# A change to a kernel

A Trainium2 kernel in raw Bass. Each change is traced through the code before it is run; then its result is given, and at the end why.

## The inputs

From the reference program:

~~~python
D_MODEL = 1024
BATCH = 1
SEQ = 512
DEPTH = 2
N_EVEN = (DEPTH + 1) // 2
N_ODD = DEPTH // 2
ALPHA = (2 * DEPTH) ** 0.25
BETA = (8 * DEPTH) ** -0.25
LN_EPS = 1e-5
MLSTM_HEADS = 4
RET_HEADS = 4
HEAD_DIM = D_MODEL // 8
MLSTM_W = MLSTM_HEADS * HEAD_DIM
RET_W = RET_HEADS * HEAD_DIM
CHUNK = 128
CONV_WIDTH = 4
IN0_SPLITS = (MLSTM_W, 2 * MLSTM_W, 3 * MLSTM_W, 4 * MLSTM_W,
              4 * MLSTM_W + MLSTM_HEADS, 4 * MLSTM_W + 2 * MLSTM_HEADS,
              4 * MLSTM_W + 2 * MLSTM_HEADS + RET_W,
              4 * MLSTM_W + 2 * MLSTM_HEADS + 2 * RET_W,
              4 * MLSTM_W + 2 * MLSTM_HEADS + 3 * RET_W)
IN0_COLS = 4 * MLSTM_W + 2 * MLSTM_HEADS + 4 * RET_W
DIL_HEADS = 8
DIL_DH = D_MODEL // 16
DIL_W = DIL_HEADS * DIL_DH
DIL_CONFIGS = ((128, 1), (512, 4), (2048, 16))
IN1_COLS = len(DIL_CONFIGS) * 3 * DIL_W
N_EXPERTS = 32
N_GROUPS = 4
EXPERTS_PER_GROUP = N_EXPERTS // N_GROUPS
TOP_K = 2
D_EXPERT = D_MODEL // 4
MOE_BLOCK = 128
def setup_inputs(seed: int = 0) -> dict:
    key = jax.random.key(seed)
    ks = jax.random.split(key, 18)
    f32 = jnp.float32
    def nrm(k, shape, scale):
        return jax.random.normal(k, shape, f32) * scale
    return {
        "x": nrm(ks[0], (BATCH, SEQ, D_MODEL), 1.0),
        "w_in_even": nrm(ks[1], (N_EVEN, D_MODEL, IN0_COLS), D_MODEL ** -0.5),
        "i_bias": nrm(ks[2], (N_EVEN, MLSTM_HEADS), 0.1),
        "f_bias": jnp.linspace(3.0, 6.0, MLSTM_HEADS)[None] + nrm(ks[3], (N_EVEN, MLSTM_HEADS), 0.1),
        "conv_w": nrm(ks[4], (N_EVEN, CONV_WIDTH, 2 * MLSTM_W), CONV_WIDTH ** -0.5),
        "conv_b": nrm(ks[5], (N_EVEN, 2 * MLSTM_W), 0.02),
        "mlstm_norm_g": 1.0 + nrm(ks[6], (N_EVEN, MLSTM_W), 0.02),
        "ret_norm_g": 1.0 + nrm(ks[7], (N_EVEN, RET_W), 0.02),
        "w_out_even": nrm(ks[8], (N_EVEN, MLSTM_W + RET_W, D_MODEL), (MLSTM_W + RET_W) ** -0.5 * BETA),
        "w_in_odd": nrm(ks[9], (N_ODD, D_MODEL, IN1_COLS), D_MODEL ** -0.5),
        "w_out_odd": nrm(ks[10], (N_ODD, DIL_W, D_MODEL), DIL_W ** -0.5 * BETA),
        "router_w": nrm(ks[11], (D_MODEL, N_EXPERTS), D_MODEL ** -0.5),
        "router_bias": nrm(ks[12], (N_EXPERTS,), 0.01),
        "w_gate": nrm(ks[13], (DEPTH, N_EXPERTS, D_MODEL, D_EXPERT), D_MODEL ** -0.5),
        "w_up": nrm(ks[14], (DEPTH, N_EXPERTS, D_MODEL, D_EXPERT), D_MODEL ** -0.5),
        "w_down": nrm(ks[15], (DEPTH, N_EXPERTS, D_EXPERT, D_MODEL), D_EXPERT ** -0.5 * BETA),
        "ln_g": 1.0 + nrm(ks[16], (DEPTH, 2, D_MODEL), 0.02),
        "ln_b": nrm(ks[17], (DEPTH, 2, D_MODEL), 0.02),
    }
def setup_inputs(seed=0):
    import zlib
    import numpy as np
    out = dict(_drawn_inputs(seed))
    spreads = {}
    factors = {'i_bias': 200.0, 'conv_b': 3.12, 'ret_norm_g': 3.468}
    for name, (base, spread) in spreads.items():
        noise = np.random.default_rng([zlib.crc32(name.encode()), seed]).standard_normal(out[name].shape)
        drawn = base * np.exp(spread * noise) if base else spread * noise
        out[name] = __import__('jax').numpy.asarray(drawn.astype(out[name].dtype))
    for name, factor in factors.items():
        out[name] = (out[name] * factor).astype(out[name].dtype)
    return out
~~~

## The kernel

This version passes the check below. Parts that the changes do not touch are left out, as marked.

~~~python
import concourse.bass as bass
from concourse import mybir
from contextlib import ExitStack, contextmanager
class Count:
    def __init__(self, eng, name="count"):
        self.eng, self.reg = eng, eng.alloc_register(name)
    def wait(self, sem, value, met):
        self.eng.reg_mov(self.reg, value)
        value = self.eng.snap(self.reg)
        self.eng.wait_ge(met, 1)
        self.eng.wait_ge(sem, value)
class Order:
    def __init__(self, eng, sem, count=None):
        self.eng, self.sem, self.n, self.loop = eng, sem, 0, None
        self.count = count or Count(eng)
    def __call__(self, ins, plain=False):
# ... lines 17 to 21 left out
        else:
            self.eng.wait_ge(self.sem, value)
# ... lines 24 to 30 left out
def trunk(nc, x, w_in_even, i_bias, f_bias, conv_w, conv_b, mlstm_norm_g, ret_norm_g, w_out_even,
# ... lines 32 to 36 left out
    P = 128
    T, D = x.shape[1], x.shape[2]
    NT, KT = T // P, D // P
    HD = D // 8
    NH = 4
    VW = HD + 1
    DH = D // 16
# ... lines 44 to 46 left out
    NFIX = 10
    TRIP = 6
# ... lines 49 to 54 left out
    C = 512
# ... lines 56 to 62 left out
    with ctx:
        KB = 1024
        BASE = 20 * KB
        class Zone:
            def __init__(self, start, size):
                self.at, self.end = start, start + size
            def take(self, name, shape, dt):
                n = 1
                for s in shape[1:]:
                    n *= s
                n *= 2 if dt == bf16 else 4
                t = nc.alloc_sbuf_tensor_at(name, shape, dt, offset=self.at)
                self.at += (n + 31) // 32 * 32
                assert self.at <= self.end, name
                return t
        low = Zone(BASE - 4 * KB, KB)
        dst_hi = low.take("dst_hi", [P, 2, NT], f32)
        dst_lo = low.take("dst_lo", [P, 2, NT], f32)
# ... lines 81 to 86 stand in the diff
        dist = const.take("dist", [P, T], f32)
        mask = const.take("mask", [P, P], f32)
        near0 = const.take("near0", [P, 256], f32)
        before = const.take("before", [P, P], bf16)
        ones_bf = const.take("ones_bf", [P, P], bf16)
        rw = const.take("rw", [P, KT, E], f32)
# ... lines 93 to 102 left out
        rwg1 = Zone(const.at + KB, KB).take("rwg1", [P, KT, E], f32)
# ... lines 104 to 114 left out
        lngb = const.take("lngb", [P, 2, D], f32)
        stat = const.take("stat", [P, 8, 6], f32)
        mv = const.take("mv", [P, 8, 2], f32)
        rstd = low.take("rstd", [P, 16], f32)
        nmr = low.take("nmr", [P, 16], f32)
# ... lines 120 to 128 left out
        xt_hi = z.take("xt_hi", [P, KT, T], f32r)
        xt_lo = z.take("xt_lo", [P, KT, T], f32r)
        R = BASE + 66 * KB
        z = Zone(R, 48 * KB)
        raw = [z.take(f"raw{i}", [P, 4, C], f32) for i in range(2)]
        wh = [z.take(f"wh{i}", [P, 4, C], f32r) for i in range(2)]
        wl = [z.take(f"wl{i}", [P, 4, C], f32r) for i in range(2)]
# ... lines 136 to 143 left out
        pads = Zone(z.at, 8 * KB)
        wif_hi = pads.take("wif_hi", [P, KT, P], f32r)
        wif_lo = pads.take("wif_lo", [P, KT, P], f32r)
# ... lines 147 to 152 left out
        gn = z.take("gn", [P, 2, NH * HD], f32)
        hm = z.take("hm", [P, NT, HD], f32)
        mvr = z.take("mvr", [P, 4 * NT, 2], f32)
# ... lines 156 to 161 stand in the diff
        pts[1].append(Zone(z.at, 8 * KB).take("pts10", [P, NT * T], f32))
# ... lines 163 to 168 stand in the diff
        quarter = pz.take("quarter", [P, 224], i32)
        rest = pz.take("rest", [P, 224], f32)
        jfloat = pz.take("jfloat", [P, 224], f32)
# ... lines 172 to 175 left out
        for i, at in enumerate((34, 82, 130)):
            z = Zone(BASE + at * KB, 48 * KB)
            wgu.append(z.take(f"wgu{i}", [P, 2, 2, KT, F], f32))
            wd.append(z.take(f"wd{i}", [P, 2, 2, D], f32))
        z = Zone(BASE + 130 * KB, 32 * KB)
        y2 = [z.take(f"y2{i}", [P, 2 * D], f32) for i in range(NT)]
        A = BASE + 178 * KB
        ht = Zone(A, 16 * KB).take("ht", [P, KT, T], f32)
        z = Zone(A, 16 * KB)
        xg = [z.take(f"xg{i}", [P, D], f32) for i in range(3)]
# ... lines 186 to 213 left out
        ga = z.take("ga", [P, 2, NT], f32)
# ... lines 215 to 242 left out
        bank = [ctx.enter_context(nc.psum_tensor(f"bank{i}", [P, 512], f32)) for i in range(8)]
        y_rows = [nc.dram_tensor(f"y_rows{i}", [2 * T, D], f32).ap() for i in range(2)]
        h_rows = [nc.dram_tensor(f"h_rows{i}", [T, D], f32).ap() for i in range(2)]
        def sem(name):
            return ctx.enter_context(nc.semaphore(name))
# ... lines 248 to 254 left out
        ln_in = sem("ln_in")
        consts = sem("consts_ready")
        xt_ps, xt_h, xt_l = sem("xt_in_psum"), sem("xt_hi_ready"), sem("xt_lo_ready")
        raw_in = [sem("raw_in0"), sem("raw_in1")]
        w_hi, w_lo = sem("w_hi_ready"), sem("w_lo_ready")
        unit_done = sem("unit_done")
# ... lines 261 to 266 left out
        bank_done = sem("even_bank_done")
# ... lines 268 to 270 left out
        s_ready, d_ready, pt_ready, o_ready = (sem(s) for s in
            ("scores_ready", "decay_ready", "weights_ready", "heads_out_ready"))
# ... lines 273 to 278 stand in the diff
            ("router_xt_in_psum", "logits_in_psum", "turned_affinities_ready", "affinities_in_psum"))
        oh_ready, cnt_ps, blk_ready, ab_ready, tb_ps, tb_ready = (sem(s) for s in
# ... lines 281 to 285 left out
        (xg_tr, xgt_a, xgt_d, gu_done, sg_ready, hh_ready, ht_tr, ht_sb, dn_done, ya_ready,
# ... lines 287 to 291 left out
        y2_in = [sem(f"y2_in{t}") for t in range(NT)]
# ... lines 293 to 299 left out
        h_scaled = sem("h_scaled")
        xe, xo = w_in_even[0], w_in_odd[0]
        woe, woo = w_out_even[0], w_out_odd[0]
        U_WOUT, U_ODD, U_WOUT2 = 16, 20, 38
        def unit_src(w, row0, col):
# ... lines 305 to 313 stand in the diff
            return bank[7][:, t * VW:(t + 1) * VW] if t < 3 else bank[6][:, 256:256 + VW]
        ODD = ((0, 0), (1, 0), (2, 0), (None, 0), (None, None), (0, 1), (1, 1), (2, 1), (None, 1))
        def loads_of(u):
            c = (u - U_ODD) // 2
# ... lines 318 to 322 left out
        CHUNK_COL = (0, C, 3 * C, 2 * C, IN_QR, IN_QR + C, IN_QR + 2 * C, IN_QR + 3 * C)
        block = ctx.enter_context(nc.Block())
        @block.sync
        def _(sp):
            for t in range(NT):
                sp.dma_start(h[:, t, :], x[0, t * P:(t + 1) * P, :]).then_inc(x_in[t], 16)
            def load_unit(u, slot, w, row0, col):
                sp.wait_ge(w_lo, u + 1)
                sp.dma_start(raw[slot][:, :, :], unit_src(w, row0, col)).then_inc(raw_in[slot], 16)
            def load_ln(n):
                if n % 2:
                    sp.wait_ge(h_scaled, n // 2 + 1)
                else:
                    sp.wait_ge(tb_ready, n // 2 + 1)
                for i, w in enumerate((ln_g, ln_b)):
                    sp.dma_start(lngb[:, i, :], w[n // 2, n % 2:n % 2 + 1, :].to_broadcast([P, D]))\
                      .then_inc(ln_in, 16)
            def load_gate_up(l, s, experts):
                for b, e in enumerate(experts):
                    for i, w in enumerate((w_gate, w_up)):
                        sp.dma_start(wgu[s][:, b, i, :, :].rearrange("p k f -> p (k f)"),
                                     w[l][ds(e, 1)].rearrange("a (p k) f -> p (a k f)", p=P)).then_inc(wgu_in[l][s], 16)
            def load_down(l, s, experts):
                for b, e in enumerate(experts):
                    sp.dma_start(wd[s][:, b, :, :].rearrange("p k n -> p (k n)"),
                                 w_down[l][ds(e, 1)].rearrange("a (p k) n -> p (a k n)", p=P)).then_inc(wd_in[l][s], 16)
            def load_pair(l, s, experts, q=None):
                if q is not None:
                    sp.wait_ge(gu_done[l], q - 2)
                load_gate_up(l, s, experts)
# ... lines 353 to 358 stand in the diff
                    load_gate_up(l, q % 3, (2 * q, 2 * q + 1))
                    if q == NFIX - 1:
                        load_ln(2 * l + 1)
                sp.wait_ge(blk_ready, l + 1)
                iters = sp.value_load(ni[0:1, 0:1], min_val=1, max_val=3)
                with sp.Fori(0, iters) as it:
                    for j in range(TRIP):
# ... lines 366 to 371 stand in the diff
                    sp.dma_start(y2[t][:, :], y_rows[l][2 * t * P:2 * (t + 1) * P, :]
                                 .rearrange("(p c) d -> p (c d)", c=2)).then_inc(y2_in[t], 16)
            for u in range(2 * 8):
                load_unit(u, u % 2, xe, u % 2 * 4 * P, slice(CHUNK_COL[u // 2], CHUNK_COL[u // 2] + C))
            for u in range(4):
                half, c = u // 2, u % 2
                if u == 3:
                    sp.wait_ge(o_ready, 8)
                    for t in range(NT):
                        sp.dma_start(h[:, t, :], x[0, t * P:(t + 1) * P, :]).then_inc(x_in[t], 16)
                load_unit(U_WOUT + u, c, woe, half * 4 * P, slice(c * C, (c + 1) * C))
            sp.wait_ge(unit_done, U_WOUT + 2)
            load_gate_up(0, 0, (0, 1))
            sp.wait_ge(w_lo, U_ODD + 2)
            load_down(0, 0, (0, 1))
            sp.wait_ge(unit_done, U_ODD + 2)
            load_pair(0, 1, (2, 3))
            load_pair(0, 2, (4, 5))
# ... lines 390 to 407 stand in the diff
            load_gate_up(1, 0, (0, 1))
            sp.wait_ge(w_lo, U_WOUT2 + 2 + 2)
            load_down(1, 0, (0, 1))
            sp.wait_ge(yl, 4)
            load_pair(1, 2, (4, 5))
            sp.wait_ge(unit_done, U_WOUT2 + 2 + 2)
            load_pair(1, 1, (2, 3))
            load_ln(2)
# ... lines 416 to 422 stand in the diff
        def _(pool):
            link = Order(pool, pool_o)
# ... lines 425 to 428 left out
            link(pool.memset(ident[:, :], 0.0))
            pool.affine_select(out=ident[:, :], in_=ident[:, :], compare_op=ALU.not_equal, fill=1.0,
# ... lines 431 to 463 left out
            pool.dma_start(gb[32:36, :], f_bias.rearrange("a h -> h a")).then_inc(gb_in, 16)
            pool.dma_start(rw[:, :, :], router_w.rearrange("(p k) e -> p k e", p=P)).then_inc(rw_in, 16)
# ... lines 466 to 471 stand in the diff
            pool.dma_start(gn[:, 1, :], ret_norm_g.to_broadcast([P, NH * HD])).then_inc(gn_in, 16)
            for n in range(NH):
# ... lines 474 to 480 left out
            def dispatch(l):
                def scatter(par, at):
                    pool.indirect_dma_start(
                        out=y_rows[l], out_offset=bass.IndirectOffsetOnAxis(ap=at, axis=0),
                        in_=yt[par][:, :], in_offset=None,
                        bounds_check=2 * T - 1, oob_is_err=False).then_inc(y_out[l][par], 16)
                def gather(s, at):
# ... lines 488 to 507 left out
                iters = pool.value_load(ni[0:1, 0:1], min_val=1, max_val=3)
                with pool.Fori(0, iters) as it, moved.rolled(it, 2 * TRIP, 0):
                    for j in range(TRIP):
                        q, s, par = TRIP * it + (NFIX + j), (NFIX + j) % 3, (NFIX + j) % 2
# ... lines 512 to 516 left out
                        link.count.wait(y_out[l][par], (TRIP // 2 * 16) * it + 16 * ((NFIX + j) // 2), consts)
# ... lines 518 to 521 left out
                for s in range(3):
                    link.count.wait(xg_in[l][s], (TRIP // 3 * 16) * iters + 16 * ((NFIX + 5 - s) // 3), consts)
                for par in range(2):
# ... lines 525 to 532 stand in the diff
            pool.iota(jdiff[:, :], pattern=[[-1, 224]], base=224, channel_multiplier=1).then_inc(near_ready, 1)
            dispatch(1)
        @block.scalar
        def _(act):
            link = Order(act, act_o)
            def split_xt(base, tiles):
                for k in tiles:
                    act.wait_ge(xt_ps, base + k + 1)
                    act.activation(xt_hi[:, k, :], bank[k][:, :], ACT.Copy).then_inc(xt_h, 1)
# ... lines 542 to 548 stand in the diff
            act.wait_ge(gate_in, 16)
            act.wait_ge(gate_zero, 1)
            act.activation(wif_hi[:, :, 0:4], wif[:, :, 0:4], ACT.Copy)
            act.activation(wif_hi[:, :, 32:36], wif[:, :, 4:8], ACT.Copy).then_inc(gate_hi, 1)
            def bank_ready(c, i):
                if i < 3:
                    act.wait_ge(bank_done, 3 * c + i + 1)
                else:
                    act.wait_ge(unit_done, 2 * c + 4)
# ... lines 558 to 589 left out
            def y_turned(n):
                act.wait_ge(xt_ps, KT + n + 1)
                dst = (yrt_hi if n >= NH else ymt_hi)[:, n % NH, :]
                act.activation(dst, bank[4 + n % NH][:, :], ACT.Copy).then_inc(xt_h, 1)
# ... lines 594 to 598 left out
            act.activation(ex[:, :], ex[:, :], ACT.Ln, bias=one[0:4, 0:1]).then_inc(gate_ln, 1)
# ... lines 600 to 648 left out
            def router(l):
                def normalise(t):
                    act.wait_ge(stat_ready, 2 * l + (1 if t < 3 else 2))
                    act.activation(h[:, t, :], h[:, t, :], ACT.Identity, scale=rstd[:, t:t + 1],
                                   bias=nmr[:, 8 + t:9 + t]).then_inc(n_ready, 1)
                    act.wait_ge(n_ready, NT * l + t + 1)
                    act.dma_start(h_rows[l][t * P:(t + 1) * P, :], h[:, t, :]).then_inc(rows_out, 16)
                def keep_turned(t):
                    act.wait_ge(rt_ps, NT * l + t + 1)
                    act.activation(ht[:, 0:4, t * P:(t + 1) * P], bank[t][:, :].rearrange("p (k t) -> p k t", t=P),
                                   ACT.Copy).then_inc(rt_a, 1)
# ... lines 660 to 667 left out
                act.activation(afft[:, :], bank[0][:, 0:P], ACT.Sigmoid, bias=bwc[:, l:l + 1]).then_inc(afft_ready, 1)
            def experts(l):
                def keep_rows(q):
# ... lines 671 to 673 left out
                    for k in range(4):
                        ins = act.activation(xgt[:, k, :], bank[0][:, k * P:(k + 1) * P], ACT.Identity,
                                             scale=lnt[:, l, 0, k:k + 1], bias=lnt[:, l, 1, k:k + 1])
                    ins.then_inc(xgt_a[l], 1)
                def pair(q, par, first):
# ... lines 679 to 684 left out
                    if not first:
                        act.wait_ge(dn_done[l], q)
                    act.activation(htt[:, :, :], bank[4][:, 0:2 * P].rearrange("p (k t) -> p k t", t=P),
                                   ACT.Copy).then_inc(ht_sb[l], 1)
                    act.wait_ge(dn_done[l], q + 1)
                def keep_y(par):
                    act.activation(yt[par][:, 0:512], bank[5][:, :], ACT.Copy).then_inc(ya_ready[l], 1)
                act.wait_ge(blk_ready, l + 1)
                keep_rows(0)
                for q in range(NFIX):
                    pair(q, q % 2, q == 0)
                    if q + 3 < NFIX:
# ... lines 697 to 704 left out
                iters = act.value_load(ni[0:1, 0:1], min_val=1, max_val=3)
                with act.Fori(0, iters) as it:
                    for j in range(TRIP):
                        par = (NFIX + j) % 2
# ... lines 709 to 719 stand in the diff
                else:
                    act.wait_ge(unit_done, U_ODD + 2 * c + 4)
                g, o = ODD[c]
                if o is None:
                    ins = act.activation(v3[:, 0, i, :], bank[i][:, :], ACT.Copy)
                elif g is None:
                    ins = act.activation(v3[:, 1:3, i, 256 * o:256 * (o + 1)],
                                         bank[i][:, :].rearrange("p (g c) -> p g c", g=2), ACT.Copy)
                elif g == 0:
                    ins = act.activation(kg0[:, 2 * o + i - 2, :], bank[i][:, :], ACT.Copy)
                else:
                    ins = act.activation(k12[:, 2 * o + i - 2, g - 1, :].rearrange("p (a j) -> p a j", a=4),
                                         perm(bank[i][:, :]), ACT.Copy)
# ... lines 733 to 749 left out
            def heads_hi(hp):
                act.wait_ge(o2_ready, hp + 1)
                act.activation(in_row_order(yo_hi[:, hp, :]), in_step_order(bank[3 if hp == 2 else 6][:, :]), ACT.Copy).then_inc(yh, 1)
# ... lines 753 to 791 left out
        def _(dve):
            link = Order(dve, dve_o)
            dve.sem_inc(w_lo, 2)
            def split_xt(base, tiles):
                for k in tiles:
                    dve.wait_ge(xt_h, base + k + 1)
                    dve.tensor_tensor(xt_lo[:, k, :], bank[k][:, :], xt_hi[:, k, :], ALU.subtract)\
# ... lines 799 to 805 stand in the diff
                link(dve.tensor_scalar(s, var, EPS, None, ALU.add))
                link(dve.tensor_scalar(y.bitcast(i32), s.bitcast(i32), -0.5, 1597463007.0, ALU.mult, ALU.add))
                for _ in range(3):
                    link(dve.scalar_tensor_tensor(w, y, -0.5, y, ALU.mult, ALU.mult))
                    link(dve.tensor_tensor(w, w, s, ALU.mult))
                    link(dve.scalar_tensor_tensor(y, w, 1.5, y, ALU.add, ALU.mult))
# ... lines 812 to 818 left out
            for u in range(2):
                split_xt(0, range(4 * u, 4 * u + 4))
# ... lines 821 to 846 left out
            def bank_ready(c, i):
                if i < 3:
                    dve.wait_ge(bank_done, 3 * c + i + 1)
                else:
                    dve.wait_ge(unit_done, 2 * c + 4)
# ... lines 852 to 869 left out
            def weigh(n):
# ... lines 871 to 874 left out
                src = (bank[4][:, :], bank[5][:, 0:384], bank[6][:, 0:256], bank[5][:, 384:512])
# ... lines 876 to 926 left out
            def y_turned(n):
                dve.wait_ge(xt_h, KT + n + 1)
                hi, lo = (yrt_hi, yrt_lo) if n >= NH else (ymt_hi, ymt_lo)
                dve.tensor_tensor(lo[:, n % NH, :], bank[4 + n % NH][:, :], hi[:, n % NH, :], ALU.subtract)\
                   .then_inc(xt_l, 1)
# ... lines 932 to 1005 left out
            def tile_stats(t, s):
                return dve.bn_stats(stat[:, 2 * t + s, :], h[:, t, s * C:(s + 1) * C])
            def out_norm(l):
                def add_and_count(t):
                    if t < 3:
                        dve.wait_ge(tile_out, 3 * l + t + 1)
                    else:
                        dve.wait_ge(unit_done, (U_WOUT2 if l else U_WOUT + 2) + 4)
                    for c in range(2):
                        hs = h[:, t, c * C:(c + 1) * C]
# ... lines 1016 to 1034 left out
            def layer_norm(n):
                for t in range(NT):
                    ins = dve.bn_aggr(mv[:, t, :], stat[:, 2 * t:2 * t + 2, :])
                link(ins)
                rsqrt(mv[:, 0:NT, 1], NT)
                dve.wait_ge(ln_in, 32 * (n + 1))
                for t in range(NT):
                    link(dve.scalar_tensor_tensor(h[:, t, :], h[:, t, :], mv[:, t, 0:1], lngb[:, 0, :],
                                                  ALU.subtract, ALU.mult))
                    dve.scalar_tensor_tensor(h[:, t, :], h[:, t, :], rstd[:, t:t + 1], lngb[:, 1, :],
                                             ALU.mult, ALU.add).then_inc(ln_out[t % 2], 1)
# ... lines 1046 to 1133 left out
            def experts(l):
# ... lines 1135 to 1142 left out
                def pair(q, first):
# ... lines 1144 to 1148 left out
                    dve.wait_ge(dn_done[l], q + 1)
                def keep_y(par):
                    dve.tensor_copy(yt[par][:, 512:D], bank[6][:, :]).then_inc(yd_ready[l], 1)
                keep_rows(0)
                for q in range(NFIX):
# ... lines 1154 to 1157 left out
                    if 1 <= q <= NT:
                        t = q - 1
                        dve.wait_ge(rows_out, 16 * NT * (l + 1))
                        dve.wait_ge(ln_in, 32 * (2 * l + 1))
                        link(dve.scalar_tensor_tensor(h[:, t, :], h[:, t, :], ALPHA, lngb[:, 0, :], ALU.mult, ALU.mult))
                        ins = dve.scalar_tensor_tensor(h[:, t, :], lngb[:, 1, :], ALPHA, h[:, t, :], ALU.mult, ALU.add)
                        if q == NT:
                            ins.then_inc(h_scaled, 1)
                iters = dve.value_load(ni[0:1, 0:1], min_val=1, max_val=3)
                with dve.Fori(0, iters) as it:
                    for j in range(TRIP):
                        par = (NFIX + j) % 2
                        pair(TRIP * it + (NFIX + j), False)
                        dve.wait_ge(y_out[l][par], (TRIP // 2 * 16) * it + 16 * ((NFIX + j) // 2))
                        keep_y(par)
            def add_experts(l):
                dve.wait_ge(h_scaled, l + 1)
                for t in range(NT):
                    dve.wait_ge(y2_in[t], 16 * (l + 1))
                    for c in range(2):
                        link(dve.scalar_tensor_tensor(h[:, t, :], y2[t][:, c * D:(c + 1) * D], ga[:, c, t:t + 1],
                                                      h[:, t, :], ALU.mult, ALU.add))
# ... lines 1180 to 1195 stand in the diff
                for a in range(4):
                    for i in range(2):
                        ins = dve.memset(acol[32 * a:32 * (a + 1), i:i + 1], float((127 + i) * a))
# ... lines 1199 to 1215 left out
            def keep_odd(c, i):
                dve.wait_ge(bank_done, 3 * (8 + c) + i + 1)
# ... lines 1218 to 1223 left out
                else:
                    hp = 2 * o + i
                    dst = (q12[:, hp, g - 1, :] if g else qg0[:, hp, :]).rearrange("p (t a j) -> p t a j", t=NT, a=4)
# ... lines 1227 to 1229 left out
            def biased(n):
# ... lines 1231 to 1233 left out
                for b in range(2):
                    s, d = bank[4 + 2 * (n % 2) + b], sc[n % 2][b]
                    dve.tensor_tensor_reduce(out=d[:, lo:256], in0=s[:, lo:256], in1=near0[:, lo:256],
                                             scale=1.0, scalar=-3.0e38, op0=ALU.add, op1=ALU.max,
                                             accum_out=mm[:, n, b, 0:1])
                    ins = dve.tensor_tensor_reduce(out=d[:, 256:T].rearrange("p (g c) -> p g c", g=2),
                                                   in0=s[:, 256:T].rearrange("p (g c) -> p g c", g=2),
                                                   in1=near1[:, :, 96 - 32 * t:224 - 32 * t],
                                                   scale=1.0, scalar=-3.0e38, op0=ALU.add, op1=ALU.max,
# ... lines 1243 to 1248 left out
            def diagonals(n):
                dve.wait_ge(p_ready, n + 1)
                link(dve.reciprocal(rd[:, n, :], dn[:, n, :]))
                for b in range(2):
                    ins = dve.tensor_scalar(dg[n % 2][b][:, :], ident[:, :], rd[:, n, b:b + 1], None, ALU.mult)
# ... lines 1254 to 1261 left out
            def heads_lo(hp):
                dve.wait_ge(yh, hp + 1)
                dve.tensor_tensor(in_row_order(yo_lo[:, hp, :]), in_step_order(bank[3 if hp == 2 else 6][:, :]),
                                  in_row_order(yo_hi[:, hp, :]), ALU.subtract).then_inc(yl, 1)
            for m in range(16):
                if m:
                    split_unit(U_ODD + m + 1, (m + 1) % 2)
                if m == 1:
# ... lines 1270 to 1275 stand in the diff
                    biased(m - 6)
                if m % 2:
# ... lines 1278 to 1284 left out
            split_unit(U_ODD + 17, 1)
# ... lines 1286 to 1318 left out
            add_experts(1)
            layer_norm(3)
        @block.tensor
        def _(pe):
            pe.sem_inc(unit_done, 2)
# ... lines 1324 to 1334 stand in the diff
                return perm(xp[:, k, :])[:, i, :]
            pe.wait_ge(ident_ready, 1)
            for t in range(NT):
                pe.wait_ge(x_in[t], 16)
                for k in range(KT):
                    ins = pe.transpose(bank[k][:, t * P:(t + 1) * P], h[:, t, k * P:(k + 1) * P], ident[:, :])
                    if t == NT - 1:
                        ins.then_inc(xt_ps, 1)
            def taps():
                pe.wait_ge(cw_in, 32)
                pe.wait_ge(xt_l, KT)
                for k in range(8):
                    ins = pe.transpose(bank[6][:, 5 * k:5 * k + 5], cwr[0:5, k * P:(k + 1) * P], ident[0:5, 0:5])
# ... lines 1348 to 1371 left out
            def even_part(u, tiles):
                c, half, slot = u // 2, u % 2, u % 2
                if tiles[0] == 0:
                    pe.wait_ge(w_lo, u + 3)
                    if c == 0:
                        pe.wait_ge(xt_l, 4 * (half + 1))
                for i in tiles:
# ... lines 1379 to 1388 left out
                    if half and i < 3:
                        ins.then_inc(bank_done, 1)
                if tiles[-1] == 3:
                    ins.then_inc(unit_done, 1)
            def out_part(c, tiles):
                if tiles[0] == 0:
                    pe.wait_ge(w_lo, U_WOUT + c + 3)
                    pe.wait_ge(xt_l, KT + NH)
                for i in tiles:
                    if c == 0:
                        pe.wait_ge(kept[i], 8)
                    else:
                        pe.wait_ge(xt_l, KT + NH + i + 1)
# ... lines 1402 to 1405 left out
                if tiles[-1] == 3:
                    ins.then_inc(unit_done, 1)
            def out_tile(hi, lo, t, c, first):
# ... lines 1409 to 1412 left out
                if t == 3:
                    ins.then_inc(unit_done, 1)
# ... lines 1415 to 1421 left out
            def logits(l):
# ... lines 1423 to 1430 left out
                pe.transpose(bank[1][:, 0:P], afft[:, :], ident[:, :]).then_inc(aff_ps, 1)
            def out_and_logits(l, hi, lo, u, first):
                def tile(t, c):
                    out_tile(hi, lo, t, c, first)
                pe.wait_ge(w_lo, u + 3)
                tile(0, 0)
                tile(1, 0)
                pe.wait_ge(w_lo, u + 4)
# ... lines 1439 to 1450 left out
            def scores(n):
# ... lines 1452 to 1458 left out
                if n == NH:
                    pe.wait_ge(xt_l, KT + NH)
                if n:
                    pe.wait_ge(pt_ready, n)
                dst = (bank[4][:, :], bank[5][:, 0:384], bank[6][:, 0:256], bank[5][:, 384:512])
# ... lines 1464 to 1481 left out
            def y_turn(n):
# ... lines 1483 to 1487 left out
                ins.then_inc(xt_ps, 1)
# ... lines 1489 to 1535 left out
            pe.wait_ge(xt_l, KT + 2 * NH)
# ... lines 1537 to 1548 left out
            def experts(l):
# ... lines 1550 to 1579 left out
                def down(q, s, first):
# ... lines 1581 to 1592 left out
                    ins.then_inc(dn_done[l], 1)
# ... lines 1594 to 1605 left out
                iters = pe.value_load(ni[0:1, 0:1], min_val=1, max_val=3)
                with pe.Fori(0, iters) as it:
                    for j in range(TRIP):
                        q, q0 = TRIP * it + (NFIX + j), NFIX + j
                        s, n = q0 % 3, (q0 + 1) % 3
                        pe.wait_ge(wgu_in[l][s], (TRIP // 3 * 64) * it + 64 * (q0 // 3 + 1))
                        gate_up(q, s, False)
                        pe.wait_ge(xg_in[l][n], (TRIP // 3 * 16) * it + 16 * ((q0 + 1) // 3 + 1))
                        turn(q + 1, n)
                        hidden_t(q, False)
                        pe.wait_ge(wd_in[l][s], (TRIP // 3 * 32) * it + 32 * (q0 // 3 + 1))
# ... lines 1617 to 1636 stand in the diff
                        for n, (xp, wp) in enumerate(((xt_hi, wh), (xt_hi, wl), (xt_lo, wh))):
                            if o is None:
                                a, b = in_order(xp, k, i), wp[slot][:, kk, :]
                            elif g is None:
                                a, b = by_residue(xp, k, i), wp[slot][:, kk, :]
                            else:
                                a, b = wp[slot][:, kk, i * P:(i + 1) * P], xp[:, k, :]
                            ins = pe.matmul(bank[i][:, :], a, b, start=(k == 0 and n == 0), stop=(k == 7 and n == 2))
                    if half and i < 3:
                        ins.then_inc(bank_done, 1)
                if tiles[-1] == 3:
                    ins.then_inc(unit_done, 1)
# ... lines 1649 to 1679 left out
            def odd_mix(hp):
# ... lines 1681 to 1686 left out
                cols = [slice((2 * hp + b) * DH, (2 * hp + b + 1) * DH) for b in range(2)]
                for s in (0, 2, 1, 3):
                    w = 1 if s == 3 else 2
                    for b in range(2):
                        at = T * s + P
                        src = pts[hp // 3][b][:, at:at + P] if s == 3 else \
                            pts[hp // 3][b][:, at:at + 2 * 384].rearrange("p (u c) -> p u c", u=2)[:, :, 0:P]
                        pe.matmul(out_of[b][:, s * P:(s + w) * P], v3[:, 0, s, cols[b]], src,
                                  start=(s == 0), stop=False)
                for g in range(2):
                    for a in range(4):
                        for b in range(2):
                            at = 256 + g * P + 32 * a
                            ins = pe.matmul(out_of[b].rearrange("p (t c) -> p t c", t=NT)[:, :, 32 * a:32 * (a + 1)],
                                            v3[:, 1 + g, a, cols[b]],
                                            pts[hp // 3][b][:, :].rearrange("p (t c) -> p t c", t=NT)[:, :, at:at + 32],
                                            start=False, stop=(g == 1 and a == 3))
                ins.then_inc(o2_ready, 1)
            def odd_out(t, c, kks):
                for kk in kks:
                    for n, (yp, wp) in enumerate(((yo_hi, wh), (yo_hi, wl), (yo_lo, wh))):
                        ins = pe.matmul(bank[4 * c + t][:, :], yp[:, kk, t * P:(t + 1) * P], wp[c][:, kk, :],
                                        start=(kk == 0 and n == 0), stop=(kk == 3 and n == 2))
# ... lines 1710 to 1716 stand in the diff
                    odd_scores(n)
                q(m, 1)
                if m in (10, 14):
# ... lines 1720 to 1751 left out
            pe.wait_ge(w_lo, U_WOUT2 + 3)
# ... lines 1753 to 1759 left out
            pe.wait_ge(w_lo, U_WOUT2 + 4)
# ... lines 1761 to 1763 left out
            for t in range(NT):
# ... lines 1765 to 1768 left out
                else:
                    last.then_inc(unit_done, 2)
# ... lines 1771 to 1790 left out
~~~

## The check

Each version is built for the chip and then run in the instruction-level simulator with its race detector on. The run must end, and the outputs must be finite and agree with the reference within bounds. A version can fail by a data race, a semaphore race, a deadlock, NaN or inf, wrong values, a read of memory that it has not written, or a refusal by the build. The simulator fills memory that was never written with NaN and refuses most reads of bytes that still belong to an earlier tile.

## Change 1, to the kernel above

~~~diff
--- before.py
+++ after.py
@@ -81,6 +81,7 @@
         dst_i = low.take("dst_i", [P, 2, NT], i32)
         lnt = low.take("lnt", [P, 2, 2, KT], f32)
         bwc = low.take("bwc", [P, 2], f32)
+        lnx = low.take("lnx", [P, 2, KT], f32)
         row_bf = low.take("row_bf", [P, P], bf16)
         const = Zone(BASE, 18 * KB)
         ident = const.take("ident", [P, P], f32)
@@ -156,6 +157,9 @@
         z = Zone(R + 48 * KB, 90 * KB)
         yo_hi, yo_lo = (Zone(z.at + i * 8 * KB, 8 * KB).take(s, [P, NT, T], f32r)
                         for i, s in enumerate(("yo_hi", "yo_lo")))
+        early_z = Zone(z.at, 16 * KB)
+        early = [early_z.take(f"early{i}", [P, 4, C], f32) for i in range(2)]
+        xt_t = Zone(z.at, 16 * KB).take("xt_t", [P, KT, T], f32)
         qg0 = z.take("qg0", [P, NT, T], f32)
         kg0 = z.take("kg0", [P, NT, T], f32)
         pts = [[], []]
@@ -163,6 +167,7 @@
         q12 = z.take("q12", [P, NT, 2, T], f32)
         pts[1].append(Zone(z.at, 8 * KB).take("pts11", [P, NT * T], f32))
         k12 = z.take("k12", [P, NT, 2, T], f32)
+        dga = Zone(z.at, 4 * KB).take("dga", [P, NT, 2, P], f32)
         pz = Zone(z.at, 16 * KB)
         near_t = pz.take("near_t", [P, 448], f32)
         jdiff = pz.take("jdiff", [P, 224], i32)
@@ -273,6 +278,10 @@
         mbd_ready, o_read, y_done = (sem(s) for s in
             ("masked_m_ready", "heads_out_read", "y_done"))
         ln_out = [sem("ln_out_even_tiles"), sem("ln_out_odd_tiles")]
+        ga_diag, right_ready, ls_ready, n_act, n_dve, xt_tr, xt_a = (sem(s) for s in
+            ("gate_diagonals_ready", "right_halves_added", "tail_scales_ready", "tail_normed_act", "tail_normed_dve",
+             "odd_xt_in_psum", "odd_xt_gain_bias"))
+        lnx_in = sem("odd_ln_columns_in")
         rows_out, xg_clear = sem("h_rows_stored"), sem("xg_cleared")
         xg_in = [[sem(f"rows_gathered{l}{i}") for i in range(3)] for l in range(2)]
         rt_ps, lg_ps, afft_ready, aff_ps = (sem(s) for s in
@@ -305,9 +314,13 @@
             return w[row0:row0 + 4 * P, col].rearrange("(k p) c -> p k c", p=P)
         def perm(ap):
             return ap.rearrange("p (j a) -> p a j", a=4)
-        def wait_ln(eng, n, t):
-            assert n % 2
-            eng.wait_ge(ln_out[t % 2], 2 * (n // 2) + t // 2 + 1)
+        def raw_of(u, slot):
+            return early[slot] if u in (U_ODD, U_ODD + 1) else raw[slot]
+        def turned(half, k):
+            b = ((4, 5, 2, 3), (6, 7, 4, 5))[half][k // 2]
+            return bank[b][:, k % 2 * 256:(k % 2 + 1) * 256]
+        def wait_ln(eng, t):
+            eng.wait_ge(ln_out[t % 2], t // 2 + 1)
         def head_out(n, t):
             if n >= NH:
                 return bank[7][:, t * HD:(t + 1) * HD]
@@ -353,6 +366,16 @@
                 if q is not None:
                     sp.wait_ge(dn_done[l], q - 2)
                 load_down(l, s, experts)
+            def odd_unit(m):
+                (g, o), dst = ODD[m // 2], raw_of(U_ODD + m, m % 2)
+                w = xo.rearrange("(p k) c -> p k c", k=KT)[:, 4 * (m % 2):4 * (m % 2) + 4, :]
+                if o is None:
+                    sp.dma_start(dst[:, :, :], w[:, :, 2 * C:3 * C]).then_inc(raw_in[m % 2], 16)
+                    return
+                src = w.rearrange("p k (g s o c) -> p k g s o c", g=3, s=3, o=2)
+                for i in range(2):
+                    part = src[:, :, i + 1, 2, o, :] if g is None else src[:, :, g, i, o, :]
+                    sp.dma_start(dst[:, :, 256 * i:256 * (i + 1)], part).then_inc(raw_in[m % 2], 16)
             def expert_weights(l):
                 for q in range(3, NFIX):
                     sp.wait_ge(gu_done[l], q - 2)
@@ -366,6 +389,10 @@
                         e = [sp.value_load(be[0:1, ds(2 * TRIP * it + (2 * j + b), 1)], min_val=0, max_val=E - 1)
                              for b in range(2)]
                         load_pair(l, (NFIX + j) % 3, e, TRIP * it + (NFIX + j))
+                if l == 0:
+                    sp.wait_ge(dn_done[0], TRIP * iters + (NFIX - 2))
+                    for m in range(2):
+                        odd_unit(m)
             def load_y(l):
                 sp.wait_ge(moe_done[l], 1)
                 for t in range(NT):
@@ -390,18 +417,9 @@
             load_ln(0)
             expert_weights(0)
             load_y(0)
-            for m in range(18):
-                (g, o), u = ODD[m // 2], U_ODD + m
-                sp.wait_ge(w_lo, u + 1)
-                w = xo[m % 2 * 4 * P:(m % 2 + 1) * 4 * P, :]
-                if o is None:
-                    src = w[:, 2 * C:3 * C].rearrange("(k p) c -> p k c", p=P)
-                    sp.dma_start(raw[m % 2][:, :, :], src).then_inc(raw_in[m % 2], 16)
-                    continue
-                src = w.rearrange("(k p) (g s o c) -> p k g s o c", p=P, g=3, s=3, o=2)
-                for i in range(2):
-                    part = src[:, :, i + 1, 2, o, :] if g is None else src[:, :, g, i, o, :]
-                    sp.dma_start(raw[m % 2][:, :, 256 * i:256 * (i + 1)], part).then_inc(raw_in[m % 2], 16)
+            for m in range(2, 18):
+                sp.wait_ge(w_lo, U_ODD + m + 1)
+                odd_unit(m)
             for c in range(2):
                 load_unit(U_WOUT2 + c, c, woo, 0, slice(c * C, (c + 1) * C))
             sp.wait_ge(unit_done, U_WOUT2 + 2)
@@ -416,7 +434,7 @@
             expert_weights(1)
             load_y(1)
             for t in range(NT):
-                wait_ln(sp, 3, t)
+                wait_ln(sp, t)
                 sp.dma_start(out[0, t * P:(t + 1) * P, :], h[:, t, :]).then_inc(out_stored, 16)
             sp.wait_ge(out_stored, 16 * NT)
         @block.gpsimd
@@ -466,6 +484,8 @@
             for l in range(2):
                 for i, w in enumerate((ln_g, ln_b)):
                     pool.dma_start(lnt[:, l, i, :], w[l, 0:1, :].rearrange("a (p k) -> p (a k)", p=P)).then_inc(lnt_in, 16)
+            for i, w in enumerate((ln_g, ln_b)):
+                pool.dma_start(lnx[:, i, :], w[0, 1:2, :].rearrange("a (p k) -> p (a k)", p=P)).then_inc(lnx_in, 16)
             pool.dma_start(rb[:, :], router_bias.rearrange("(a e) -> a e", a=1).to_broadcast([P, E]))\
                 .then_inc(rw_in, 16)
             pool.dma_start(gn[:, 0, :], mlstm_norm_g.to_broadcast([P, NH * HD])).then_inc(gn_in, 16)
@@ -525,8 +545,7 @@
                     link.count.wait(y_out[l][par], (TRIP // 2 * 16) * iters + 16 * (NFIX // 2), consts)
                 pool.memset(sidx[0][:, :], 0).then_inc(moe_done[l], 1)
             dispatch(0)
-            for t in (2, 3):
-                wait_ln(pool, 1, t)
+            pool.wait_ge(n_dve, 4)
             pool.iota(near0[:, :], pattern=[[1, 256]], base=-P, channel_multiplier=-4, **exact)
             for i in range(2):
                 pool.iota(near1[:, i, :], pattern=[[4, 224]], base=-4 * 96, channel_multiplier=-4, **exact)
@@ -542,7 +561,7 @@
             def split_unit(u, slot):
                 act.wait_ge(raw_in[slot], 16 * loads_of(u))
                 act.wait_ge(unit_done, u + 1)
-                act.activation(wh[slot][:, :, :], raw[slot][:, :, :], ACT.Copy).then_inc(w_hi, 1)
+                act.activation(wh[slot][:, :, :], raw_of(u, slot)[:, :, :], ACT.Copy).then_inc(w_hi, 1)
             for u in range(2):
                 split_xt(0, range(4 * u, 4 * u + 4))
                 split_unit(u, u)
@@ -709,11 +728,23 @@
                         pair(TRIP * it + (NFIX + j), par, False)
                         act.wait_ge(y_out[l][par], (TRIP // 2 * 16) * it + 16 * ((NFIX + j) // 2))
                         keep_y(par)
+            def turned_half(half):
+                act.wait_ge(ls_ready, half + 1)
+                for t in (2 * half, 2 * half + 1):
+                    act.activation(h[:, t, C:D], bank[4 + t][:, :], ACT.Identity, scale=rstd[:, t:t + 1],
+                                   bias=nmr[:, 8 + t:9 + t]).then_inc(n_act, 1)
+                for k in range(KT):
+                    act.wait_ge(xt_tr, KT * half + k + 1)
+                    act.activation(xt_t[:, k, 256 * half:256 * (half + 1)], turned(half, k), ACT.Identity,
+                                   scale=lnx[:, 0, k:k + 1], bias=lnx[:, 1, k:k + 1]).then_inc(xt_a, 1)
             router(0)
             experts(0)
             for u in range(2):
-                split_xt(16, range(4 * u, 4 * u + 4))
                 split_unit(U_ODD + u, u)
+            act.wait_ge(lnx_in, 32)
+            act.wait_ge(w_lo, U_ODD + 4)
+            for half in range(2):
+                turned_half(half)
             def keep_odd(c, i):
                 if i < 3:
                     act.wait_ge(bank_done, 3 * (8 + c) + i + 1)
@@ -799,7 +830,7 @@
                        .then_inc(xt_l, 1)
             def split_unit(u, slot):
                 dve.wait_ge(w_hi, u + 1)
-                dve.tensor_tensor(wl[slot][:, :, :], raw[slot][:, :, :], wh[slot][:, :, :], ALU.subtract)\
+                dve.tensor_tensor(wl[slot][:, :, :], raw_of(u, slot)[:, :, :], wh[slot][:, :, :], ALU.subtract)\
                    .then_inc(w_lo, 1)
             def rsqrt(var, n, at=0):
                 y, w, s = rstd[:, at:at + n], nwt[:, at:at + n], nmr[:, at:at + n]
@@ -1180,16 +1211,64 @@
                     for s in range(2):
                         ins = tile_stats(t, s)
                 link(ins)
+            def gate_diagonals():
+                for t in range(NT):
+                    for c in range(2):
+                        ins = dve.tensor_scalar(dga[:, t, c, :], ident[:, :], ga[:, c, t:t + 1], None, ALU.mult)
+                ins.then_inc(ga_diag, 1)
+            def add_left(t):
+                hs = h[:, t, 0:C]
+                dve.wait_ge(y2_in[t], 16)
+                for c in range(2):
+                    link(dve.scalar_tensor_tensor(hs, y2[t][:, c * D:c * D + C], ga[:, c, t:t + 1], hs, ALU.mult, ALU.add))
+                tile_stats(t, 0)
+                dve.wait_ge(right_ready, t + 1)
+                return dve.bn_stats(stat[:, 2 * t + 1, :], bank[4 + t][:, :])
+            def scales_and_left(half):
+                at = 2 * half
+                for t in (at, at + 1):
+                    ins = dve.bn_aggr(mv[:, t, :], stat[:, 2 * t:2 * t + 2, :])
+                link(ins)
+                rsqrt(mv[:, at:at + 2, 1], 2, at)
+                dve.scalar_tensor_tensor(nmr[:, 8 + at:10 + at], mv[:, at:at + 2, 0], -1.0, rstd[:, at:at + 2],
+                                         ALU.mult, ALU.mult).then_inc(ls_ready, 1)
+                dve.wait_ge(ls_ready, half + 1)
+                for t in (at, at + 1):
+                    dve.tensor_scalar(h[:, t, 0:C], h[:, t, 0:C], rstd[:, t:t + 1], nmr[:, 8 + t:9 + t],
+                                      ALU.mult, ALU.add).then_inc(n_dve, 1)
+            def split_turned(half, ks):
+                cols = slice(256 * half, 256 * (half + 1))
+                for k in ks:
+                    dve.wait_ge(xt_a, KT * half + k + 2)
+                    link(dve.tensor_copy(xt_hi[:, k:k + 2, cols], xt_t[:, k:k + 2, cols]))
+                    dve.tensor_tensor(xt_lo[:, k:k + 2, cols], xt_t[:, k:k + 2, cols], xt_hi[:, k:k + 2, cols],
+                                      ALU.subtract).then_inc(xt_l, 1)
+            def turn_and_split():
+                dve.wait_ge(h_scaled, 1)
+                add_left(0)
+                link(add_left(1))
+                scales_and_left(0)
+                add_left(2)
+                split_turned(0, (0, 2))
+                link(add_left(3))
+                split_turned(0, (4, 6))
+                scales_and_left(1)
+                split_turned(1, (0, 2, 4, 6))
+            def gain_and_bias():
+                dve.wait_ge(xt_tr, 2 * KT)
+                dve.wait_ge(ln_in, 2 * 32)
+                for t in range(NT):
+                    link(dve.tensor_tensor(h[:, t, :], h[:, t, :], lngb[:, 0, :], ALU.mult))
+                    link(dve.tensor_tensor(h[:, t, :], h[:, t, :], lngb[:, 1, :], ALU.add))
             for t in range(NT):
                 dve.wait_ge(x_in[t], 32)
             out_norm(0)
             route(0)
             experts(0)
-            add_experts(0)
-            layer_norm(1)
+            gate_diagonals()
             for u in range(2):
-                split_xt(16, range(4 * u, 4 * u + 4))
                 split_unit(U_ODD + u, u)
+            turn_and_split()
             def q_scales():
                 for i in range(8):
                     ins = dve.memset(qsc[64 * (i % 2):64 * (i % 2) + 64, i // 2:i // 2 + 1], DH ** -0.5 / SLOPES[i])
@@ -1270,6 +1349,8 @@
                     q_scales()
                 if m == 2:
                     distances()
+                if m == 4:
+                    gain_and_bias()
                 if m % 2:
                     keep_odd(m // 2, 0)
                 if 6 <= m < 14:
@@ -1324,11 +1405,6 @@
             def keep_warm(n, b=7):
                 for _ in range(n):
                     pe.matmul(bank[b][:, :], ident[:, :], dist[:, :], start=True, stop=True)
-            def transpose_tiles(nk, src):
-                for k in range(nk):
-                    for t in range(NT):
-                        ins = pe.transpose(bank[k][:, t * P:(t + 1) * P], src(k, t), ident[:, :])
-                    ins.then_inc(xt_ps, 1)
             def in_order(xp, k, i):
                 return xp[:, k, i * P:(i + 1) * P]
             def by_residue(xp, k, i):
@@ -1617,20 +1693,57 @@
                         down(q, s, False)
             router(0)
             experts(0)
-            for t in (2, 3):
-                wait_ln(pe, 1, t)
+            def right_halves():
+                pe.wait_ge(ga_diag, 1)
+                pe.wait_ge(h_scaled, 1)
+                for t in range(NT):
+                    pe.wait_ge(y2_in[t], 16)
+                    for c in range(2):
+                        pe.matmul(bank[4 + t][:, :], dga[:, t, c, :], y2[t][:, c * D + C:(c + 1) * D],
+                                  start=(c == 0), stop=False)
+                    pe.matmul(bank[4 + t][:, :], ident[:, :], h[:, t, C:D], start=False, stop=True).then_inc(right_ready, 1)
+            def turn_half(half):
+                pe.wait_ge(n_act, 2 * half + 2)
+                pe.wait_ge(n_dve, 2 * half + 2)
+                if half:
+                    pe.wait_ge(xt_a, 4)
+                for k in range(KT):
+                    for j in range(2):
+                        ins = pe.transpose(turned(half, k)[:, j * P:(j + 1) * P], h[:, 2 * half + j, k:D:KT], ident[:, :])
+                    ins.then_inc(xt_tr, 1)
+            def first_part(v, half):
+                if half == 0:
+                    pe.wait_ge(w_lo, U_ODD + v + 3)
+                pe.wait_ge(xt_l, 2 * KT + 4 * half + 2 * (v + 1))
+                cols = slice(256 * half, 256 * (half + 1))
+                for i in range(4):
+                    if v == 0 and half == 0 and i == 2:
+                        pe.wait_ge(xt_a, KT)
+                    for kk in range(4):
+                        k = 4 * v + kk
+                        for n, (xp, wp) in enumerate(((xt_hi, wh), (xt_hi, wl), (xt_lo, wh))):
+                            ins = pe.matmul(bank[i][:, cols], wp[v][:, kk, i * P:(i + 1) * P], xp[:, k, cols],
+                                            start=(k == 0 and n == 0), stop=(k == 7 and n == 2))
+                    if half and v and i < 3:
+                        ins.then_inc(bank_done, 1)
+                if half:
+                    ins.then_inc(unit_done, 1)
             pe.wait_ge(moe_done[0], 1)
-            keep_warm(0)
-            transpose_tiles(KT, lambda k, t: h[:, t, k * P:(k + 1) * P])
+            keep_warm(8)
+            right_halves()
+            turn_half(0)
+            first_part(0, 0)
+            turn_half(1)
+            first_part(1, 0)
+            first_part(0, 1)
+            first_part(1, 1)
             def odd_part(v, tiles):
                 c, half, slot = v // 2, v % 2, v % 2
                 g, o = ODD[c]
                 if tiles[0] == 0:
                     pe.wait_ge(w_lo, U_ODD + v + 3)
-                    if c == 0:
-                        pe.wait_ge(xt_l, 2 * KT + 4 * (half + 1))
                 for i in tiles:
-                    if half == 0 and c:
+                    if half == 0:
                         pe.wait_ge(kept[i], 8 + c)
                     for kk in range(4):
                         k = 4 * half + kk
@@ -1710,7 +1823,7 @@
                 return ins
             def q(v, i):
                 odd_part(v, range(i, i + 1))
-            for m in range(16):
+            for m in range(2, 16):
                 n = m - 6
                 q(m, 0)
                 if 0 <= n < 8:
~~~

### Trace

1. Hunks in order.
- `lnx` (64 B) joins `low`.
- `early` and `xt_t` are laid at R+48K. `dga` is laid where `pz` starts.
- Eight semaphores are new. `raw_of` and `turned` are new, and `wait_ln` loses `n`.
- SP: `odd_unit` uses `(p k)` rows. Units 0 and 1 load early, and 2..17 keep the `w_lo` wait.
- Pool: `lnx` loads, and the wait becomes `n_dve` 4.
- ACT: `split_xt(16, ...)` goes and `turned_half` comes.
- DVE: `add_experts(0)` and `layer_norm(1)` go. Diagonals, `turn_and_split` and a late `gain_and_bias` come.
- PE: `transpose_tiles` goes. `keep_warm(8)`, `right_halves`, `turn_half` and `first_part` come, and the loop starts at m=2.

2. Low zone. The printed takes are 32+32+32+128+32+64+256+64+64 = 704 of 1024 B. Other takes are left out, so the total cannot be formed.

3. Does `early` overwrite live weights? It covers BASE+114K..130K. Slot 1 starts at 82K with 32K of `wgu1`, so `wd1` is 114..130K. With N = 10+6*iters pairs, q=N-3 is 13 for iters=1, and 13 mod 3 = 1; it is the last use of slot 1. SP waits `dn_done[0] >= TRIP*iters + 8` = N-2, the count after q=N-3. Closed.

4. `xt_t` over `early`: ACT waits `w_lo >= U_ODD+4`. The counter starts at 2, so this means unit U_ODD+1 has been split by DVE. Later `qg0`/`kg0` overwrite `xt_t` after a `bank_done` from `first_part(1,1)`, which waited for `xt_l` 24, the last DVE read. Closed.

5. `dga` at 162..166K overlays `wd2`. DVE's last `wait_ge(dn_done[l], q + 1)` covers all down products, so the write is safe. Pool rewrites the area after `n_dve` 4, which follows `ls_ready` 2, hence `right_ready` 4, hence PE's reads of `dga`.

6. Are the weight rows and activations consistent? Row p*8+k of `xo` meets `h[:, ..., k:D:KT]`, whose partition j is feature 8j+k. `lnx` is also `(p k)`. Every unit 0..17 uses `odd_unit`, so the later parts agree as well.

7. Counts.
- `xt_l` is 16 before. Each half adds 4, and the waits are 18, 20, 22, 24.
- `unit_done` rises once in each of `first_part(0,1)` and `first_part(1,1)`. `bank_done` rises three times in the latter.
- ACT's split of U_ODD+2 needs `unit_done` U_ODD+3, given when `wh[0]` is last read.
- `raw_in` still gets two DMAs per unit. Unit 2 is issued only after unit 0 is split.
- `wait_ln` now counts only `layer_norm(3)`: 1 and 2 per parity, matching `t // 2 + 1`.

8. Removed waits: `layer_norm(1)` waited for `ln_in` 64, and `gain_and_bias` now does. It also waits `xt_tr` 16, so PE has read all of `h` before the in-place update. `load_ln(2)` waits `tb_ready` 2, which belongs to layer 1's routing.

9. DVE tail. `add_left` links its in-place adds, and `link(add_left(1))` precedes `bn_aggr`. `rsqrt` for half 1 uses columns 2..3 of `rstd`/`nmr`, while ACT reads columns 0..1 and 8..9. The normalising op waits on `ls_ready`. Arithmetic: ALPHA-scaled `h` plus two gated rows, then (v-mean)*rstd, then gain and bias, as before.

10. Accumulation bits in `first_part`. Half 0 of bank i starts in (0,0) and ends in (1,0). Only then does (0,1) clear the bank's bits for columns 256..511. The Trainium skill's page "PSUM — Partial Sum Buffer" says that such a start clears bits across the bank but not data, so the finished half survives.

11. Bank reuse between phases. `turn_half(0)` writes bank 4 after `n_act` 2 and `n_dve` 2, so ACT's and DVE's reads of banks 4 and 5 are over. Banks 2 and 3 hold k=4..7. `first_part(0,0)` waits `xt_a` 8 at i=2. `turn_half(1)` takes banks 6, 7, 4, 5 after `n_act` 4, `n_dve` 4 and `xt_a` 4. These hold.

12. Within one bank: is a read kept apart from the next write? By `turned`, k=0 is bank 4 columns 0..255 and k=1 is bank 4 columns 256..511. PE runs two transposes for k=0, then `ins.then_inc(xt_tr, 1)`, and goes straight to k=1 with no wait. ACT waits `xt_tr >= 1` and reads bank 4 columns 0..255. So ACT's read for k=0 and PE's transposes for k=1 touch one bank on all quadrants, and nothing orders them. The same holds for k=2/3, 4/5 and 6/7 and in half 1: eight pairs. The bytes are disjoint, so this is not an ordinary overlap. The same PSUM page says that PE writing and ScalarE reading one bank and quadrant at once is a collision even at disjoint columns, and that the guard must be per bank.

13. Does a later line close it? PE waits for `xt_a` only at 4 before half 1 and at 8 inside `first_part`, both after k=1 is issued. The removed `transpose_tiles` filled all four tile columns of a bank before its single increment, so it had no such exposure.

14. Deadlock. PE's `right_halves` needs only DVE's diagonals, `h_scaled` and `y2_in`. DVE needs `right_ready`, ACT needs `ls_ready`, PE then needs `n_act`/`n_dve`, and ACT then needs `xt_tr`. The chain runs forward. `keep_warm(8)` writes bank 7 before PE's own start there, after `moe_done`.

15. Weighing. Aliases, counts and values hold where printed. What remains is the half-bank handoff in `turn_half`: the signal for k=0 is followed at once by a PE write into the bank ACT is told to read. It stands on every schedule as an unordered pair. If only byte overlap were counted, the version would likely pass. Since a bank conflict is within the check, the forecast is a race on PSUM bank 4 at the first turned pair.

Verdict before the run: it fails with a data race (chance of passing: 44 in 100).

### Result

The version failed with a data race.

~~~text
PsumBankConflict: PSUM bank conflict (core 0): Activation READ(bank4) and the earlier PE WRITE(bank4) both use PSUM bank 4, partitions 0-31, and nothing orders them: the earlier instruction is PE instruction #1851 and engine Activation is only synchronized with PE instructions through #1849.
Prior Instruction I-7701 :  PE Matmult out=[dt.float32@bank4_set+384:[[512, 128], [1, 128]]] in=[dt.float32@ident_56_set:[[128, 128], [1, 128]], dt.float32@h_93_set+1025:[[4096, 128], [8, 128]]] start_tensor_calc=True stop_tensor_calc=True is_transpose=True tile_size=(128, 128) tile_position=(0, 0)  update:S[odd_xt_in_psum]++1
Current Instruction I-2767 : ACT Activation wait:S[odd_xt_in_psum]>=1 out=[dt.float32@xt_t_126_set:[[4096, 128], [1, 256]]] in=[dt.float32@bank4_set:[[512, 128], [1, 256]], dt.float32@lnx_54_set+8:[[16, 128], [1, 1]], dt.float32@lnx_54_set:[[16, 128], [1, 1]], 0] func=ActivationFunctionType.Identity  update:S[odd_xt_gain_bias]++1
~~~

## Trying a fix

Step 12 found it: the message's ACT read waits `odd_xt_in_psum` >= 1, so it knows PE only through #1849, while transpose #1851 writes bank4+384 for k=1. The repair must hold both reads of a bank until its second half is turned; ACT's wait alone covers all eight pairs.

~~~diff
--- before.py
+++ after.py
@@ -735,5 +735,5 @@
                                    bias=nmr[:, 8 + t:9 + t]).then_inc(n_act, 1)
                 for k in range(KT):
-                    act.wait_ge(xt_tr, KT * half + k + 1)
+                    act.wait_ge(xt_tr, KT * half + k // 2 * 2 + 2)
                     act.activation(xt_t[:, k, 256 * half:256 * (half + 1)], turned(half, k), ACT.Identity,
                                    scale=lnx[:, 0, k:k + 1], bias=lnx[:, 1, k:k + 1]).then_inc(xt_a, 1)
~~~

Waits become 2, 2, 4, 4, 6, 6, 8, 8, plus 8 in half 1, so each read follows all four transposes into its bank. PE raises all eight counts of a half without an inner wait, so no cycle arises. Reuse in half 1 stays behind `xt_a` 4, and banks 2 and 3 behind `xt_a` 8. The main risk is a second fault hidden in left-out lines or in the many new aliases. Chance of passing: 85 in 100.

The patched version passed the check.

The run confirms that ACT's later wait orders each read behind every transpose into its bank; the patched version was not run on a chip. It cures the fault and keeps the whole change. It gives up only the overlap that was the fault: ACT's read of one half of a bank beside PE's transposes into the other. Signalling once per bank in `turn_half`, with the waits on `xt_tr` recounted, would be another place to mend. Holding both reads is not the only repair, as the try's "must" has it: PE could instead wait, before it turns the second half of a bank, for ACT's read of the first.

## Why change 1 failed

The deciding rule is in the message and on the PSUM page of the Trainium skill: the guard goes by bank × quadrant, not by address. On a chip, by that page, a PE write against a ScalarE read raised `PSUM_COLLISION` even at disjoint columns, and colliding readers mostly got wrong data. Before the change, `transpose_tiles` signalled only a full bank, and PE's next transposes went to another one.

The trace in hindsight. The forecast was right. Step 12 decided it and predicted the reported bank and pair of accesses; its eight pairs recount as four banks in each of two halves. Step 7 has a false detail: it says that `raw_in` gets two DMAs per unit, but for units 8 and 9, where `ODD[4]` has `o` None, `odd_unit` issues one and returns, as the old loop did; the fault does not rest on it. Step 2 could not form the full sum of the low zone, while step 5's address for `dga` follows from printed takes. The patched version shows that the aliases of steps 3 to 5, the other counts of step 7, the bank reuse of step 11 and the chain of step 14 hold in the simulator. The doubt in step 15, whether only byte overlap is counted, is settled by the message: the bank counts.

To carry over. When a change packs two separately signalled results into one PSUM bank on the same 32-partition quadrant, check whether the writer goes on there after the first signal while another engine reads; signal once per bank, make the reader wait for the bank's last write, or make the writer wait.
